# A change to a kernel

A Trainium2 kernel in Tile. Each change is traced through the code before it is run; then its result is given, and at the end why.

## The inputs

From the reference program:

~~~python
D_MODEL = 1024
BATCH = 1
SEQ = 256
DEPTH = 4
GRID_W = 64
CTX_LEN = 256
N_MIXERS = 3
N_A = (DEPTH + 2) // 3
N_B = (DEPTH + 1) // 3
N_C = DEPTH // 3
NORM_EPS = 1e-6
ROPE_BASE = 10000.0
Q_BLOCK = 128
NEG_INF = -1e30
MOD_GAIN = 0.5
A_HEADS = 8
A_Q_RANK = 512
A_KV_RANK = 256
A_NOPE = 128
A_ROPE = 64
A_VDIM = 128
A_WIDTH = A_HEADS * A_VDIM
A_IN = A_Q_RANK + A_KV_RANK + A_ROPE + A_WIDTH
B_HEADS = 16
B_KV_HEADS = 4
B_GROUP = B_HEADS // B_KV_HEADS
B_HDIM = 64
B_WINDOW = 128
B_BLOCK = 128
B_WIDTH = B_HEADS * B_HDIM
B_KVW = B_KV_HEADS * B_HDIM
B_IN = B_WIDTH + 2 * B_KVW + B_WIDTH
C_WIDTH = D_MODEL
C_ORDER = 2
C_SHORT = 3
C_BANDS = 16
C_EMB = 1 + 2 * C_BANDS
C_FFN = 64
C_TARGET = 1e-2
C_FAST = 0.3
C_SLOW = 1.5
C_MIN_DECAY = math.log(C_TARGET) / C_SLOW
C_MAX_DECAY = math.log(C_TARGET) / C_FAST
C_FILTER_GAIN = 0.1
C_IN = (C_ORDER + 1) * C_WIDTH + C_WIDTH
DEPTH_2 = 1
CHUNK = 64
D_POOL = D_MODEL // 2
POOL_WINDOWS = (2, 4, 8, 16)
D_MLSTM = D_MODEL // 2
def setup_inputs(seed=0):
    out = dict(first_inputs(seed))
    for name, value in second_inputs(seed + 1).items():
        if name != "x":
            out[name + "_2"] = value
    return out
def setup_inputs(seed=0):
    import zlib
    import numpy as np
    out = dict(_drawn_inputs(seed))
    spreads = {}
    factors = {'g_pre': 4.435,
     'g_post': 3.992,
     'a_g_q': 8.0,
     'a_g_kv': 3.86,
     'b_sink': 8.0,
     'c_conv_b': 3.661,
     'c_f_freq': 8.0,
     'b_rg_2': 15.549,
     'b_re_2': 41.656,
     'g_head_2': 4.256,
     'pool_scale_2': 3.17}
    for name, (base, spread) in spreads.items():
        noise = np.random.default_rng([zlib.crc32(name.encode()), seed]).standard_normal(out[name].shape)
        drawn = base * np.exp(spread * noise) if base else spread * noise
        out[name] = __import__('jax').numpy.asarray(drawn.astype(out[name].dtype))
    for name, factor in factors.items():
        out[name] = (out[name] * factor).astype(out[name].dtype)
    return out
~~~

## The kernel

This version passes the check below. Parts that the changes do not touch are left out, as marked.

~~~python
import math
from contextlib import ExitStack
import numpy as np
import concourse.bass as bass
import concourse.tile as tile
from concourse import mybir
from concourse._compat import with_exitstack
F32 = mybir.dt.float32
F32R = mybir.dt.float32r
BF16 = mybir.dt.bfloat16
I32 = mybir.dt.int32
AF = mybir.ActivationFunctionType
# ... lines 13 to 16 left out
P = 128
# ... lines 18 to 23 left out
_C_SIZES = [
    ("ident", 128), ("ropec", 128), ("ropes", 128), ("causal", 128),
# ... lines 26 to 35 left out
def _constants():
# ... lines 37 to 42 left out
    put("ident", np.eye(P))
# ... lines 44 to 81 left out
    zt[:33] = z.T
    deltas = np.abs(np.linspace(MIN_DECAY, MAX_DECAY, 1024, dtype=f32))
    dec = np.exp((-t * deltas).astype(f32).astype(np.float64)).astype(f32)
    dec = dec.reshape(P, 2, 1024)
    return {
        "k_const": c,
        "k_dft": np.ascontiguousarray(dft),
# ... lines 89 to 94 stand in the diff
        E = stack.enter_context
        self.pers = E(tc.tile_pool(name="pers", bufs=1))
        self.sm = E(tc.tile_pool(name="sm", bufs=4))
        self.ps = E(tc.tile_pool(name="ps", bufs=1, space=PSUM))
        self.dram = E(tc.tile_pool(name="dram", bufs=1, space=DRAM))
        self.q = []
        self.pop = 0
        self.due = 0
    def open_a(self, stack):
        tc = self.tc
        E = stack.enter_context
        self.big = E(tc.tile_pool(name="big", bufs=25))
        self.rawp = E(tc.tile_pool(name="rawp", bufs=3))
        self.wp = E(tc.tile_pool(name="wp", bufs=10))
        self.tmp = E(tc.tile_pool(name="tmp", bufs=1))
    def acc(self):
        return self.ps.tile([P, 512], F32, tag="acc", bufs=4, name="acc")
    def tp(self):
        return self.ps.tile([P, 512], F32, tag="tp", bufs=2, name="tp")
    def oo(self):
        return self.ps.tile([P, 512], F32, tag="oo", bufs=2, name="oo")
    def t2(self, dt=F32):
        return self.tmp.tile([P, 512], dt, tag="t2", bufs=6, name="t2")
    def t4(self, dt=F32):
        return self.tmp.tile([P, 1024], dt, tag="t4", bufs=3, name="t4")
    def small(self, n=8, tag="sm"):
        return self.sm.tile([P, 8], F32, tag=tag, name=tag)[:, 0:n]
    def bigrows(self, n, dt=F32, width=512):
        per = 1024 // width
        tiles = [self.big.tile([P, 1024], dt, tag="S4", name="S4") for _ in range((n + per - 1) // per)]
        return _Rows(tiles, per, width)
    def bg(self, n=1):
        for _ in range(n):
            if self.q:
                self.q.pop(0)()
    def tick(self):
        if self.due >= 1:
            self.due -= 1
            self.bg()
# ... lines 134 to 136 left out
    def setup(self):
        nc, A = self.nc, self.A
# ... lines 139 to 153 left out
        self.ident = self.const("ident")
        self.cols = self.pers.tile([P, 3, P], F32, name="cols")
        self.colsf = self.cols.rearrange("p a b -> p (a b)")
        def turn(b):
            ps = self.tp()
            nc.tensor.transpose(ps[:, 0:P], rows[:, b, :], self.ident)
            nc.vector.tensor_copy(self.cols[:, b, :], ps[:, 0:P])
        turn(2)
# ... lines 162 to 165 left out
        th = self.sm.tile([P, 16], F32, tag="cth", bufs=1, name="cth")
        nc.scalar.activation(th, cc, AF.Tanh, scale=0.5)
# ... lines 168 to 175 left out
        for s in range(2):
            for t in range(2):
                self.resid.append(self.pers.tile([P, 1024], F32, name=f"res{t}") if s
                                  else self.bigrows(1, F32, 1024).at(0))
        def rest():
# ... lines 181 to 189 left out
            turn(0)
            turn(1)
# ... lines 192 to 196 left out
            nc.scalar.activation(self.identr, self.ident, AF.Copy)
            self.selr = self.pers.tile([P, 2, P], F32R, name="selr")
            nc.scalar.activation(self.selr.rearrange("p a b -> p (a b)"), c2[:, 256:512], AF.Copy)
# ... lines 200 to 202 left out
            nc.vector.tensor_copy(self.identb, self.ident)
# ... lines 204 to 214 left out
    def split(self, hi, lo, src):
        self.nc.scalar.activation(hi, src, AF.Copy)
        self.nc.vector.tensor_tensor(lo, src, hi.bitcast(F32), op=ALU.subtract)
    def wchunk(self, apf, kt, n, scales=None):
# ... lines 219 to 221 left out
        for k0 in range(0, kt, kp):
            m = min(kp, kt - k0)
            raw = self.rawp.tile([P, 1024], F32, tag="raw", name="raw")[:, 0:m * n]
            hi = self.wp.tile([P, 1024], F32R, tag="w4", name="w4")[:, 0:m * n]
            lo = self.wp.tile([P, 1024], F32R, tag="w4", name="w4")[:, 0:m * n]
            self.due += self.pop
            src = apf(k0, m)
            dst = raw.rearrange("p (k n) -> p k n", k=m)
            if len(src.shape) == 4:
                dst = dst.rearrange("p k (h c) -> p k h c", h=src.shape[2])
                for q in range(m):
                    nc.sync.dma_start(dst[:, q], src[:, q])
            else:
                nc.sync.dma_start(dst, src)
            if scales is None:
                self.split(hi, lo, raw)
            else:
                for q in range(m):
                    sl = slice(q * n, (q + 1) * n)
                    sc = scales(k0 + q)
                    nc.scalar.activation(hi[:, sl], raw[:, sl], AF.Copy, scale=sc)
                    nc.vector.scalar_tensor_tensor(lo[:, sl], raw[:, sl], sc, hi[:, sl].bitcast(F32),
                                                   op0=ALU.mult, op1=ALU.subtract)
            for q in range(m):
                out.append((hi[:, q * n:(q + 1) * n], lo[:, q * n:(q + 1) * n]))
        return out
    def wcols(self, ap2, c0, n, kt, scales=None):
        return self.wchunk(
            lambda k0, m: ap2[k0 * P:(k0 + m) * P, c0:c0 + n].rearrange("(k p) n -> p k n", p=P), kt, n, scales)
    def mm3(self, ps, lh, ll, rh, rl, start, stop):
        mm = self.nc.tensor.matmul
        mm(ps, lh, rh, start=start, stop=False)
        mm(ps, lh, rl, start=False, stop=False)
        mm(ps, ll, rh, start=False, stop=stop)
    def projT(self, w, act, tiles, evac, n=512, view=None):
        kt = len(w)
        v = view or (lambda a: a)
        for i in range(0, len(tiles), 2):
            pair = tiles[i:i + 2]
            accs = {}
            for k0 in range(0, kt, 4):
                self.tick()
                for t in pair:
                    if k0 == 0:
                        accs[t] = self.acc()
                    for k in range(k0, min(kt, k0 + 4)):
# ... lines 268 to 270 left out
                    if k0 + 4 >= kt:
                        evac(t, accs.pop(t))
    def tileF(self, w, act, f, cols, ps, pick=None):
# ... lines 274 to 281 left out
    def projF(self, w, act, c0, c1, nf, evac, split=False):
        cols = [(c0, c1)] if not split else [(c0, (c0 + c1) // 2), ((c0 + c1) // 2, c1)]
        if split:
            accs = [self.acc() for _ in range(nf)]
# ... lines 286 to 302 left out
    def sumsq(self, src, ss):
        self.nc.scalar.activation(self.junk[:, 0:src.free_size()], src, AF.Square, accum_out=ss)
    def mods(self, l):
        nc, A = self.nc, self.A
        m = {
            "mt": self.sm.tile([P, 2, 2, 8], F32, tag="mt", bufs=2, name="mt"),
            "G": self.sm.tile([P, 2, 8], F32, tag="mG", bufs=2, name="mG"),
        }
        def load(st, ci):
            c0 = ci * 256
            st["raw"] = []
            for kh in range(2):
                raw = self.rawp.tile([P, 1024], F32, tag="rawm", bufs=2, name="rawm").rearrange("p (k n) -> p k n", k=4)
                nc.sync.dma_start(raw, A["w_mod"][l][kh * 512:(kh + 1) * 512, c0:c0 + 256]
                                  .rearrange("(k p) n -> p k n", p=P))
                st["raw"].append(raw)
            if ci >= 8:
# ... lines 320 to 322 left out
                st["g"] = g[:, 0:256], g[:, 256:512]
# ... lines 324 to 326 left out
        def multiply(st, ci):
            ps = self.oo()[:, 0:256]
            for kh in range(2):
                for g in range(4):
                    nc.tensor.matmul(ps[32 * g:32 * g + 32], self.cond[:, 4 * kh + g, :], st["raw"][kh][:, g, :],
                                     start=kh == 0, stop=kh == 1)
            if ci < 8:
                st["ev"] = self.t2()[:, 0:256]
                nc.any.tensor_copy(st["ev"], ps)
            else:
                hl = self.t2(F32R)
                st["ev"] = hl[:, 0:256], hl[:, 256:512]
                self.split(*st["ev"], ps)
        def place(st, ci):
            ev = st["ev"]
            if ci < 8:
                tp = self.tp()[:, 0:256]
                for f in range(2):
                    nc.tensor.transpose(tp[:, f * P:(f + 1) * P], ev[:, f * P:(f + 1) * P], self.ident)
                kind, k0 = 1 - ci // 4, ci % 4 * 2
                for r in range(2):
                    o = m["mt"][:, kind, r, k0:k0 + 2]
                    nc.vector.tensor_reduce(
                        o, tp.rearrange("p (f g j) -> p f g j", f=2, g=4)[:, :, :, r], axis=AX.X, op=ALU.add)
# ... lines 351 to 356 left out
            else:
                gp, bb = st["g"]
                b = self.oo()
# ... lines 360 to 367 left out
        def item(ci):
            st = {}
            return [lambda: load(st, ci), lambda: multiply(st, ci), lambda: place(st, ci)]
# ... lines 371 to 373 left out
    def tr_split(self, src, s, nk, hi, lo, mod=None):
        nc = self.nc
        c = slice(s * 256, s * 256 + 256)
        for kp in range(0, nk, 2):
            ps = self.tp()
            for kk in range(2):
                for t in range(2):
                    nc.tensor.transpose(ps[:, kk * 256 + t * P:kk * 256 + (t + 1) * P],
                                        src[t][:, (kp + kk) * P:(kp + kk + 1) * P], self.ident)
# ... lines 383 to 386 left out
            else:
# ... lines 388 to 390 left out
                for kk in range(2):
                    k = kp + kk
                    nc.scalar.activation(t3[:, kk], ps3[:, kk], AF.Identity, scale=G[:, k:k + 1],
                                         bias=0.0 if Sh is None else Sh[:, k:k + 1])
                nc.any.tensor_copy(h, t3)
                nc.vector.tensor_tensor(l, t3, h.bitcast(F32), op=ALU.subtract)
# ... lines 397 to 479 left out
    def softmax(self, S, n, scale, head=None):
# ... lines 481 to 490 left out
        nc.scalar.activation(p, S, AF.Exp, scale=scale, bias=nm, accum_out=sm)
# ... lines 492 to 499 left out
    def pT(self, p2, nk):
        nc = self.nc
        PT = self.t4().rearrange("p (k n) -> p k n", k=4)
# ... lines 503 to 511 left out
        nc.scalar.activation(th, ps, AF.Tanh, scale=0.5)
        nc.vector.scalar_tensor_tensor(dst, th, 1.0, ps, op0=ALU.add, op1=ALU.mult)
    def mla(self, l, j, hh, hl, nxt):
        nc, A = self.nc, self.A
# ... lines 516 to 518 left out
        tiles = [0, 1, 2, 3] if full else [2, 3]
        q0 = 0 if full else 256
        scale = 192.0 ** -0.5
# ... lines 522 to 576 left out
        for hg in range(0, 8, 2):
# ... lines 578 to 587 left out
            for hx in range(2):
                h = hg + hx
                for s in streams:
# ... lines 591 to 599 left out
                    PT = self.pT(p2, n // P)
# ... lines 601 to 607 left out
        for half in range(2):
# ... lines 609 to 614 left out
    def swa(self, l, hh, hl, m):
        nc, A = self.nc, self.A
        act = lambda k: (hh.at(k), hl.at(k))
        w_in = A["b_w_in"][0]
        tiles = [0, 1, 2, 3]
        gate = [None, None]
        scale = 64.0 ** -0.5
# ... lines 622 to 654 left out
        for hp in range(8):
            if hp % 2 == 0:
                wg = self.wcols(w_in, 1536 + 128 * hp, 256, 8)
# ... lines 658 to 693 left out
        for half in range(2):
# ... lines 695 to 699 left out
    def load_dft(self):
        nc = self.nc
        raw = self.t4()
# ... lines 703 to 711 left out
        nc.vector.tensor_scalar(a, ps, b, freq, op0=ALU.add, op1=ALU.mult)
# ... lines 713 to 720 left out
    def filters(self):
        nc, A = self.nc, self.A
# ... lines 723 to 731 left out
        ps = self.tp()
# ... lines 733 to 735 left out
        ps = self.tp()
# ... lines 737 to 744 left out
        def part(o, u):
# ... lines 746 to 792 left out
            def item(d):
                st = {}
# ... lines 795 to 797 left out
    def hyena(self, l, hh, hl, m):
        nc, A = self.nc, self.A
# ... lines 800 to 803 left out
        def conv_short(ps, f):
# ... lines 805 to 811 left out
            tp = self.tp()
            uv = u.rearrange("p (s j par) -> p par s j", s=2, par=2)
            for par in range(2):
                for s in range(2):
                    q = 2 * par + s
                    nc.tensor.transpose(tp[:, q * P:(q + 1) * P], uv[:, par, s], self.ident)
            return tp.rearrange("p (q c) -> p q c", q=4)
        four = lambda a: a.rearrange("p (q c) -> p q c", q=4)
        S4 = lambda dt=F32: self.bigrows(1, dt, 1024).at(0)
        wload = lambda j, u: self.wcols(A["c_w_in"][0], j * 1024 + 256 * u, 256, 8)
        both = [(0, 512)]
        def proj(w, j, u, fl, dst, cols=both):
# ... lines 824 to 826 left out
            sl = slice(fl * P, fl * P + P)
# ... lines 828 to 831 left out
        def dft(o, u, z):
            K = S4()
# ... lines 834 to 836 left out
            for d in range(2):
                sp = []
                for par in range(2):
                    ps = self.acc()
                    q = slice(par * 512, par * 512 + 512)
                    self.mm3(ps, dh[:, 2 * d + par], dl[:, 2 * d + par], z[0][:, q], z[1][:, q], True, True)
                    sp.append(ps)
                x = self.t4()
                e = self.t2()
                nc.scalar.activation(e, sp[0], AF.Copy)
                nc.vector.tensor_tensor(x[:, 0:512], e, sp[1], op=ALU.add)
                a, b = (e, sp[1]) if d == 0 else (sp[1], e)
                nc.vector.tensor_tensor(x[:, 512:1024], a, b, op=ALU.subtract)
                X.append(x)
            def prod(eng, out, x, kind):
                for q in range(2):
                    h = slice(q * 512, (q + 1) * 512)
# ... lines 854 to 856 left out
            Ys, Y2 = S4(), S4()
# ... lines 858 to 860 left out
            nc.vector.tensor_tensor(Y2, X[0], Y2, op=ALU.subtract)
# ... lines 862 to 864 left out
            for d, Y in ((0, Y2), (1, Ys)):
                for par in range(2):
                    op = ALU.add if (d == 0) == (par == 0) else ALU.subtract
                    t = self.t2()
                    nc.vector.tensor_tensor(t, Y[:, 0:512], Y[:, 512:1024], op=op)
                    hl_ = S4(F32R)
                    h_, l_ = hl_[:, 0:512], hl_[:, 512:1024]
                    self.split(h_, l_, t)
                    ab.append((h_, l_))
            return ab
        def inv(ab):
            y = [self.oo() for _ in range(2)]
# ... lines 877 to 883 left out
        z = (S4(F32R), S4(F32R))
        wg = wload(3, 0)
        gate = self.bigrows(2)
        accs = [self.acc() for _ in range(4)]
        for s in range(2):
            for i in range(4):
                self.tileF((wz, wg)[i // 2], act, i % 2, [(s * 256, s * 256 + 256)], accs[i][:, s * 256:s * 256 + 256])
        for f in range(2):
            t = conv_short(accs[f], f)
            sl = slice(f * P, f * P + P)
            self.split(four(z[0])[:, :, sl], four(z[1])[:, :, sl], t)
            self.gate2(gate.at(f), accs[2 + f])
        for u in range(4):
            if u:
                wg = wload(3, u)
                gate = self.bigrows(2)
                for f in range(2):
                    ps = self.acc()
                    self.tileF(wg, act, f, both, ps)
# ... lines 903 to 905 left out
            gx0 = S4()
# ... lines 907 to 909 left out
            z1 = (S4(F32R), S4(F32R))
            for par in range(2):
                sl = slice(par * 512, par * 512 + 512)
# ... lines 913 to 916 left out
            gx1 = S4()
# ... lines 918 to 920 left out
            if u < 3:
                wz = wload(0, u + 1)
                z = (S4(F32R), S4(F32R))
# ... lines 924 to 927 left out
            z2 = self.t4()
            for par in range(2):
                sl = slice(par * 512, par * 512 + 512)
                nc.vector.tensor_tensor(z2[:, sl], y[par], gx1[:, sl], op=ALU.mult)
            for f in range(2):
                tp = self.tp()
                for q in range(4):
                    nc.tensor.transpose(tp[:, q * P:(q + 1) * P], four(z2)[:, q, f * P:(f + 1) * P], self.ident)
                gv = gate.at(f).rearrange("p (s j par) -> p par s j", s=2, par=2)
                for par in range(2):
                    nc.vector.scalar_tensor_tensor(
                        gv[:, par], tp[:, par * 256:par * 256 + 256].rearrange("p (s j) -> p s j", s=2), 0.5,
                        gv[:, par], op0=ALU.mult, op1=ALU.mult)
            gates.append(gate)
        for half in range(2):
            oh, ol = self.bigrows(4, F32R), self.bigrows(4, F32R)
            for i in range(2):
                self.split(oh.pair(2 * i), ol.pair(2 * i), gates[2 * half + i].pair(0))
            ohl.append((oh, ol))
        self.outproj(A["c_w_out"][0], ohl, [0, 1, 2, 3], m)
    def hybrid(self):
        nc, A = self.nc, self.A
# ... lines 950 to 953 left out
        T2 = [0, 1]
# ... lines 955 to 961 left out
        bif = self.sm.tile([64, 1], F32, tag="bif", bufs=1, name="bif")
        for i in range(2):
            nc.gpsimd.dma_start(bif[32 * i:32 * i + 4], A["b_if_2"][0:1, 4 * i:4 * i + 4].rearrange("a b -> b a"))
        pif = self.oo()[0:64, 0:256]
# ... lines 966 to 992 left out
        nc.vector.scalar_tensor_tensor(a[:, 128:384], f, 0.0, e, op0=ALU.min, op1=ALU.subtract)
        F = scan(a, ALU.add)
        nc.vector.tensor_tensor(gf[0:4], ig, F, op=ALU.subtract)
# ... lines 996 to 1003 left out
        tpg = self.tp()
        for t in T2:
            nc.tensor.transpose(tpg[:, t * 64:t * 64 + 64], gf[:, t * P:(t + 1) * P], self.ident[0:64, 0:64])
        gT = self.sm.tile([P, 2, 64], F32, tag="gT", bufs=1, name="gT")
        nc.vector.tensor_copy(gT.rearrange("p a b -> p (a b)"), tpg[:, 0:128])
        en = self.sm.tile([P, 2, 4], F32, tag="en", bufs=1, name="en")
        nc.scalar.activation(en, gT[:, :, 32:36], AF.Exp, scale=-1.0)
        qk = []
        for i, nm in enumerate(("conv_q", "conv_k")):
            rows = self.bigrows(4, F32, 256)
            qk.append(rows)
            def ev(fi, ps, rows=rows, nm=nm):
                u = ps[:, 0:256]
                y = self.t2()[:, 0:256]
                nc.scalar.activation(y, u, AF.Copy, scale=self.colap(nm, 12 + fi))
# ... lines 1019 to 1026 left out
        va = [self.bigrows(1, F32, 1024).at(0)[:, 0:528].rearrange("p (h c) -> p h c", h=4) for _ in T2]
        for t in T2:
            nc.gpsimd.memset(va[t][:, :, 128:129], 1.0)
        w = self.wcols(w_in, 1536, 512, 8)
        self.projT(w, act, T2, lambda t, ps: nc.any.tensor_copy(va[t][:, :, 0:128], ps.rearrange("p (h c) -> p h c", h=4)))
        hm2 = self.bigrows(2)
        hm = [hm2.at(t) for t in T2]
        nq = self.sm.tile([P, 2, 4], F32, tag="nq", bufs=1, name="nq")
# ... lines 1035 to 1037 left out
        for hp in range(0, 4, 2):
            num = [self.oo() for _ in T2]
            for hx in range(2):
                h = hp + hx
                nb = self.tp()[:, 0:256]
                nc.tensor.matmul(nb, self.ident[0:4, h:h + 1].broadcast_to([4, P]), nM, start=True, stop=True)
                ws = []
                for si in T2:
# ... lines 1046 to 1056 left out
                    ws.append(wt)
                sl = slice(hx * 129, hx * 129 + 129)
# ... lines 1059 to 1061 left out
            for t in T2:
# ... lines 1063 to 1077 left out
        def ev_u(g, ps):
            wnd = 2 << g
            bufs = []
            for _ in range(2):
                b = self.t2()[:, 0:272]
                nc.gpsimd.memset(b[:, 0:16], 0.0)
                bufs.append(b)
            nc.vector.tensor_copy(bufs[0][:, 16:272], ps[:, 0:256])
            a, b = bufs
# ... lines 1087 to 1092 left out
            nc.vector.scalar_tensor_tensor(dd, a[:, 16:272], 1.0 / wnd, ps[:, 0:256], op0=ALU.mult, op1=ALU.subtract)
            ic = self.const("invcnt")[:, g * 16:g * 16 + wnd - 1]
            nc.vector.tensor_tensor(dd[:, 0:wnd - 1], a[:, 16:15 + wnd], ic, op=ALU.mult)
            nc.vector.tensor_tensor(dd[:, 0:wnd - 1], dd[:, 0:wnd - 1], ps[:, 0:wnd - 1], op=ALU.subtract)
            yp = self.tp()[:, 0:256]
            nc.tensor.matmul(yp, wpl[:, g], dd, start=True, stop=True)
            sc = self.colap("pool_scale", g)
            nc.scalar.activation(ypr[0].at(g), yp, AF.Copy, scale=sc)
            nc.vector.scalar_tensor_tensor(ypr[1].at(g), yp, sc, ypr[0].at(g).bitcast(F32), op0=ALU.mult, op1=ALU.subtract)
# ... lines 1102 to 1107 left out
        so = [so2.at(t) for t in T2]
        def ev_o(t, ps):
            nc.scalar.activation(so[t], ps, AF.Tanh, scale=0.5)
            nc.vector.scalar_tensor_tensor(so[t], so[t], 1.0, ghb, op0=ALU.add, op1=ALU.mult)
        w = self.wcols(w_in, 2048, 512, 8)
        self.projT(w, act, T2, ev_o)
        for t in T2:
            mv = self.sm.tile([P, 4, 2], F32, tag="mv", bufs=2, name="mv")
            for h in range(4):
                st = self.small(6, "bn")
                nc.vector.bn_stats(st, hm[t][:, h * P:(h + 1) * P])
                nc.vector.bn_aggr(mv[:, h], st)
            v = self.small(4, "ln_v")
            nc.vector.tensor_scalar(v, mv[:, :, 1], EPS, None, op0=ALU.add)
            r = self.small(4, "ln_r")
            nc.gpsimd.tensor_tensor(r, v, self.nhalf[:, 0:4], op=ALU.pow)
            for h in range(4):
                x = hm[t][:, h * P:(h + 1) * P]
                nc.vector.tensor_scalar(x, x, mv[:, h, 0:1], r[:, h:h + 1], op0=ALU.subtract, op1=ALU.mult)
# ... lines 1127 to 1132 stand in the diff
            for i, (c0, wb, br) in enumerate(((2568, "w_br_a_2", ypr), (3592, "w_br_b_2", hmr))):
                th = {}
                def ev_g(t, ps):
                    th[t] = self.t2()
                    nc.scalar.activation(th[t], ps, AF.Tanh, scale=0.5)
                def ev_y(t, ps):
                    if i == 0:
                        nc.vector.scalar_tensor_tensor(mg[t][:, sl], th[t], 1.0, ps, op0=ALU.add, op1=ALU.mult)
                    else:
                        nc.vector.scalar_tensor_tensor(th[t], th[t], 1.0, ps, op0=ALU.add, op1=ALU.mult)
                        nc.vector.tensor_tensor(mg[t][:, sl], mg[t][:, sl], th[t], op=ALU.add)
                w = self.wcols(w_in, c0 + half * 512, 512, 8)
# ... lines 1145 to 1150 stand in the diff
        nc.sync.dma_start(self.wr[:, 0:8, 0:4], A["w_rg_2"][0].rearrange("(k p) c -> p k c", p=P))
        nc.sync.dma_start(self.wr[:, 0:8, 4:36], A["w_re_2"][0].rearrange("(k p) c -> p k c", p=P))
        nc.gpsimd.dma_start(self.wr[:, 8, 0:4], A["b_rg_2"].broadcast_to([P, 4]))
        nc.gpsimd.dma_start(self.wr[:, 8, 4:36], A["b_re_2"].broadcast_to([P, 32]))
        mr = (self.bigrows(8, F32R, 256), self.bigrows(8, F32R, 256))
        self.tr_split(mg, 0, 8, *mr)
        self.ss = [self.small(2, "hy_ss") for _ in T2]
        self.h2 = [self.t4() for _ in T2]
        h2T = self.bigrows(8, F32, 256)
        self.logits = [self.oo()[:, 0:36] for _ in T2]
        for half in range(2):
            sl = slice(half * 512, half * 512 + 512)
            def ev_m(t, ps):
# ... lines 1164 to 1166 left out
                self.sumsq(res[t][:, sl], self.ss[t][:, half:half + 1])
                tp = self.tp()
                for k in range(4):
                    nc.tensor.transpose(tp[:, k * P:(k + 1) * P], a[:, k * P:(k + 1) * P], self.ident)
                dst = h2T.tiles[half].rearrange("p (k n) -> p k n", k=4)[:, :, t * P:(t + 1) * P]
                nc.any.tensor_copy(dst, tp.rearrange("p (k n) -> p k n", k=4))
                for k in range(4 * half, 4 * half + 4):
                    nc.tensor.matmul(self.logits[t], h2T.at(k)[:, t * P:(t + 1) * P], self.wr[:, k],
                                     start=k == 0, stop=k == 7)
            w = self.wcols(A["w_out_2"][0], half * 512, 512, 8)
            self.projT(w, lambda k: (mr[0].at(k), mr[1].at(k)), T2, ev_m)
    def first_max(self, src, n, oh):
        nc = self.nc
        mx = self.sm.tile([P, 2], F32, tag="fm_m", bufs=4, name="fm_m")
        nc.vector.tensor_reduce(mx, src, axis=AX.X, op=ALU.max)
        eq = self.sm.tile([P, 2, 8], F32, tag="fm_e", bufs=2, name="fm_e")[:, :, 0:n]
        nc.vector.tensor_tensor(eq, src, mx.unsqueeze(2).broadcast_to([P, 2, n]), op=ALU.is_ge)
        io = bc(self.const("iota")[:, 0:n], 2)
        nc.vector.scalar_tensor_tensor(eq, eq, -64.0, io, op0=ALU.mult, op1=ALU.add)
        ix = self.sm.tile([P, 2], F32, tag="fm_i", bufs=4, name="fm_i")
# ... lines 1187 to 1216 stand in the diff
            nc.vector.tensor_tensor(r2[:, t:t + 1], self.ss[t][:, 0:1], self.ss[t][:, 1:2], op=ALU.add)
        r = self.rstd(r2, 1024, 2)
        lg = one("lg", 2, 36)
        for t in T2:
            nc.vector.scalar_tensor_tensor(lg[:, t], self.logits[t], r[:, t:t + 1], self.wr[:, 8],
                                           op0=ALU.mult, op1=ALU.add)
        hx = []
        for t in T2:
# ... lines 1225 to 1230 stand in the diff
        og = ohg.unsqueeze(3).broadcast_to(sh4)
        gmax = self.first_max(lg[:, :, 0:4], 4, ohg)
        eg = one("eg", 2, 4)
        nc.vector.tensor_tensor(eg, lg[:, :, 0:4], gmax.unsqueeze(2).broadcast_to([P, 2, 4]), op=ALU.subtract)
        nc.scalar.activation(eg, eg, AF.Exp)
        pg = one("pg", 2)
# ... lines 1237 to 1239 left out
        Am = self.sm.tile([P, 2, 32], BF16, tag="Am", bufs=1, name="Am")
# ... lines 1241 to 1247 left out
        nc.vector.tensor_tensor(e2, m2, m1, op=ALU.subtract)
# ... lines 1249 to 1251 left out
        nc.vector.tensor_tensor(by(Am), a8.unsqueeze(2).broadcast_to(sh4), og, op=ALU.mult)
# ... lines 1253 to 1257 left out
        for t in T2:
            hi, lo = hx[t]
            nc.vector.scalar_tensor_tensor(lo, self.h2[t], r[:, t:t + 1], hi.bitcast(F32), op0=ALU.mult, op1=ALU.subtract)
        ps = self.tp()
# ... lines 1262 to 1272 left out
        nc.vector.tensor_tensor(by(W), w8.unsqueeze(2).broadcast_to(sh4), og, op=ALU.mult)
# ... lines 1274 to 1278 left out
        flag = self.sm.tile([P, 1], I32, tag="flag", bufs=1, name="flag")
# ... lines 1280 to 1282 left out
        yacc = [[self.acc() for _ in range(2)] for _ in T2]
        iot = bc(self.const("iota"), 4)
        def group(grp):
            es = slice(4 * grp, 4 * grp + 4)
            Pm = []
            for t in T2:
                p = self.t2(F32R).rearrange("p (e u s) -> p e u s", e=4, u=2)
                for u in range(2):
# ... lines 1291 to 1298 stand in the diff
                    c = slice((kp + kk) * P, (kp + kk + 1) * P)
                    for i, t in enumerate(T2):
                        for part in range(2):
                            nc.tensor.matmul(ps[:, kk * 256:kk * 256 + 256], hx[t][part][:, c],
                                             Pm[t][:, :, 0],
# ... lines 1304 to 1310 stand in the diff
                    for t in T2:
                        nc.tensor.transpose(ps[:, e * 256 + t * P:e * 256 + (t + 1) * P].bitcast(F32R),
                                            dup(t, ep + e), self.identr)
                nc.any.tensor_copy(PT[:, ep:ep + 2], ps.rearrange("p (e n) -> p e n", e=2))
            ps = self.tp()
            for e in range(4):
                for t in T2:
                    nc.tensor.matmul(ps[:, e:e + 1], dup(t, e).bitcast(F32), W[:, t, 4 * grp + e:4 * grp + e + 1],
                                     start=t == 0, stop=t == 1)
            sw = self.small(4, "sw")
# ... lines 1321 to 1381 stand in the diff
            ss = self.small(4, "fi_ss")
            for hf in range(2):
                for t in T2:
                    x = res[t][:, hf * 512:hf * 512 + 512]
                    if add:
                        nc.vector.tensor_tensor(x, x, yacc[t][hf], op=ALU.add)
                    self.sumsq(x, ss[:, 2 * t + hf:2 * t + hf + 1])
# ... lines 1389 to 1392 left out
            for t in T2:
                y = self.t4()
# ... lines 1395 to 1398 left out
        with tc.If(rv > 0):
            h2T = self.bigrows(8, F32, 256)
            for t in T2:
                a = self.t4()
                nc.vector.tensor_tensor(a, hx[t][0].bitcast(F32), hx[t][1].bitcast(F32), op=ALU.add)
                for kp in range(0, 8, 4):
                    ps = self.tp()
                    for kk in range(4):
                        nc.tensor.transpose(ps[:, kk * P:(kk + 1) * P], a[:, (kp + kk) * P:(kp + kk + 1) * P], self.ident)
                    for kk in range(4):
                        nc.vector.tensor_copy(h2T.at(kp + kk)[:, t * P:(t + 1) * P], ps[:, kk * P:(kk + 1) * P])
            with tc.For_i(0, 32, 1) as e:
                wc = self.sm.tile([P, 2], F32, tag="wc", bufs=2, name="wc")
                nc.sync.dma_start(wc, wov_d[:, :, bass.ds(e, 1)].rearrange("p t o -> p (t o)"))
                ld = lambda src, k0, n: src[bass.ds(e, 1), k0 * P:(k0 + n) * P, :].rearrange("o (k p) n -> p (o k) n", p=P)
                g, u, d = [], [], []
                for i in range(4):
                    for lst, src in ((g, wg_), (u, wu_)):
                        s = S4().rearrange("p (k n) -> p k n", k=2)
                        nc.sync.dma_start(s, ld(src, 2 * i, 2))
                        lst += [s[:, 0], s[:, 1]]
                for i in range(4):
                    s = S4().rearrange("p (k n) -> p k n", k=1)
                    nc.sync.dma_start(s, ld(wd_, i, 1))
                    d.append(s[:, 0])
                for t in T2:
                    pg_, pu_ = self.acc(), self.acc()
                    for k in range(8):
                        lx = h2T.at(k)[:, t * P:(t + 1) * P]
                        nc.tensor.matmul(pg_, lx, g[k], start=k == 0, stop=k == 7)
                        nc.tensor.matmul(pu_, lx, u[k], start=k == 0, stop=k == 7)
                    sg = self.t2()
                    nc.scalar.activation(sg, pg_, AF.Silu)
                    nc.vector.tensor_tensor(sg, sg, pu_, op=ALU.mult)
                    ps = self.tp()
                    for k in range(4):
                        nc.tensor.transpose(ps[:, k * P:(k + 1) * P], sg[:, k * P:(k + 1) * P], self.ident)
                    hT = self.t2()
                    nc.vector.tensor_copy(hT, ps)
                    for hf in range(2):
                        dn = self.oo()
                        for k in range(4):
                            nc.tensor.matmul(dn, hT[:, k * P:(k + 1) * P], d[k][:, hf * 512:hf * 512 + 512],
                                             start=k == 0, stop=k == 3)
                        x = res[t][:, hf * 512:hf * 512 + 512]
                        nc.vector.scalar_tensor_tensor(x, dn, wc[:, t:t + 1], x, op0=ALU.mult, op1=ALU.add)
            final(False)
    def run(self, out):
# ... lines 1447 to 1454 left out
        for l in range(4):
# ... lines 1456 to 1462 left out
            self.pop, self.due = 1, 0
# ... lines 1464 to 1472 left out
def skewed(items):
    n = max(len(i) for i in items)
    def turn(j):
        for s in range(n - 1, -1, -1):
            if 0 <= j - s < len(items):
                items[j - s][s]()
    return [lambda j=j: turn(j) for j in range(len(items) + n - 1)]
class _Rows:
    def __init__(self, tiles, per, width):
        self.tiles, self.per, self.width = tiles, per, width
    def at(self, r):
        o = r % self.per * self.width
        return self.tiles[r // self.per][:, o:o + self.width]
    def pair(self, r):
        o = r % self.per
        return self.tiles[r // self.per].rearrange("p (k n) -> p k n", n=self.width)[:, o:o + 2]
# ... lines 1489 to 1497 left out
_INS = [
# ... lines 1499 to 1502 left out
    "w_re_2", "b_re_2", "w_e_gate_2", "w_e_up_2", "w_e_down_2", "g_final_2",
]
_OUTS = [((1, 256, 1024), "float32")]
def kernel(**inputs):
# ... lines 1507 to 1510 left out
    for name, a in [(n, inputs[n]) for n in _INS] + list(_constants().items()):
        a = np.ascontiguousarray(a)
        arrays[f"in_{name}_dram"] = a
        names.append(name)
        args.append(nc.dram_tensor(f"in_{name}_dram", a.shape, mybir.dt.from_np(a.dtype), kind="ExternalInput").ap())
    outs = []
    for i, (shape, dtype) in enumerate(_OUTS):
        dt = mybir.dt.from_np(np.dtype(dtype))
        outs.append(nc.dram_tensor(f"out_{i}_dram", shape, dt, kind="ExternalOutput").ap())
# ... lines 1520 to 1523 left out
~~~

## The check

Each version is built for the chip and then run in the instruction-level simulator with its race detector on. The run must end, and the outputs must be finite and agree with the reference within bounds. A version can fail by a data race, a semaphore race, a deadlock, NaN or inf, wrong values, a read of memory that it has not written, or a refusal by the build. The simulator fills memory that was never written with NaN and refuses most reads of bytes that still belong to an earlier tile. Tile gives a tile its slot at its first write; tiles of one tag take their slots in the order in which the code first writes them, while other ready work may be reordered; a deadlock over slots is found when the kernel is built.

## Change 1, to the kernel above

~~~diff
--- before.py
+++ after.py
@@ -89,6 +89,7 @@
         "k_z": zt,
         "k_dec": np.ascontiguousarray(dec),
     }
+EXPERT_TAGS = ["S4"] * 10 + ["rawm"] * 2 + ["S4"] * 8 + ["raw"] * 3 + ["w4"] * 10 + ["S4"] * 2
 class _Builder:
     def __init__(self, tc, A, stack):
         self.tc, self.nc, self.A = tc, tc.nc, A
@@ -1127,6 +1128,8 @@
             nc.vector.scalar_tensor_tensor(hm[t], hm[t], 0.5, so[t], op0=ALU.mult, op1=ALU.mult)
         hmr = (self.bigrows(4, F32R, 256), self.bigrows(4, F32R, 256))
         self.tr_split(hm, 0, 4, *hmr)
+        self.xw = []
+        self.q += [lambda: self.more_experts(1)] * 12 + [lambda: self.more_experts(2)] * 4
         mg = [self.t4() for _ in T2]
         for half in range(2):
             sl = slice(half * 512, half * 512 + 512)
@@ -1145,6 +1148,7 @@
                 self.projT(w, act, T2, ev_g)
                 w = self.wcols(A[wb][0], half * 512, 512, 4)
                 self.projT(w, lambda k: (br[0].at(k), br[1].at(k)), T2, ev_y)
+        self.bg(max(0, len(self.q) - 4))
         gf = self.bigrows(1, F32, 1024).at(0)
         nc.gpsimd.dma_start(gf, A["g_ffn_2"].broadcast_to([P, 1024]))
         self.wr = self.t2()[:, 0:324].rearrange("p (k c) -> p k c", k=9)
@@ -1187,30 +1191,28 @@
         nc.vector.tensor_reduce(ix, eq, axis=AX.X, op=ALU.min)
         nc.vector.tensor_tensor(oh, eq, ix.unsqueeze(2).broadcast_to([P, 2, n]), op=ALU.is_equal)
         return mx
+    def more_experts(self, n):
+        for _ in range(n):
+            p = len(self.xw)
+            if p == 32 * 12:
+                return
+            tag = EXPERT_TAGS[p % len(EXPERT_TAGS)]
+            pool, bufs = {"S4": (self.big, 25), "w4": (self.wp, 10), "raw": (self.rawp, 3), "rawm": (self.rawp, 2)}[tag]
+            a = pool.tile([P, 1024], F32, tag=tag, bufs=bufs, name=tag)
+            e, i = divmod(p, 12)
+            if i < 8:
+                src = self.A[("w_e_gate_2", "w_e_up_2")[i % 2]][0, e, (i // 2) * 256:(i // 2) * 256 + 256, :]
+                self.nc.sync.dma_start(a.rearrange("p (k n) -> p k n", k=2), src.rearrange("(k p) n -> p k n", p=P))
+            else:
+                self.nc.sync.dma_start(a, self.A["w_e_down_2"][0, e, (i - 8) * P:(i - 7) * P, :])
+            self.xw.append(a)
     def moe(self, out):
         nc, A, tc = self.nc, self.A, self.tc
         T2 = [0, 1]
         res = self.resid[2:4]
         S4 = lambda dt=F32: self.bigrows(1, dt, 1024).at(0)
         wg_, wu_, wd_ = (A[n][0] for n in ("w_e_gate_2", "w_e_up_2", "w_e_down_2"))
-        def pieces(e):
-            g, u, d = [], [], []
-            spots = [S4() for _ in range(6)]
-            spots += [self.wp.tile([P, 1024], F32, tag="w4", name="w4") for _ in range(4)]
-            spots.append(self.rawp.tile([P, 1024], F32, tag="raw", name="raw"))
-            spots.append(self.rawp.tile([P, 1024], F32, tag="rawm", bufs=2, name="rawm"))
-            at = lambda src, k0, n: src[e, k0 * P:(k0 + n) * P, :].rearrange("(k p) n -> p k n", p=P)
-            for i in range(4):
-                for lst, src, o in ((g, wg_, 0), (u, wu_, 4)):
-                    s = spots[o + i].rearrange("p (k n) -> p k n", k=2)
-                    nc.sync.dma_start(s, at(src, 2 * i, 2))
-                    lst += [s[:, 0], s[:, 1]]
-            for i in range(4):
-                s = spots[8 + i]
-                nc.sync.dma_start(s, wd_[e, i * P:(i + 1) * P, :])
-                d.append(s)
-            return g, u, d
-        ready = [pieces(0), pieces(1)]
+        self.more_experts(33 - len(self.xw))
         one = lambda tag, *sh: self.sm.tile([P, *sh], F32, tag=tag, bufs=1, name=tag)
         r2 = one("r2", 2)
         for t in T2:
@@ -1225,6 +1227,7 @@
             hi, lo = S4(F32R), S4(F32R)
             nc.scalar.activation(hi, self.h2[t], AF.Copy, scale=r[:, t:t + 1])
             hx.append((hi, lo))
+        self.more_experts(2)
         sh4 = [P, 2, 4, 8]
         by = lambda a: a.rearrange("p t (g e) -> p t g e", g=4)
         ohg = one("ohg", 2, 4)
@@ -1291,8 +1294,7 @@
                     nc.vector.tensor_tensor(p[:, :, u], pos[:, t, es].unsqueeze(2).broadcast_to([P, 4, 64]), iot,
                                             op=ALU.is_equal)
                 Pm.append(p)
-            spot = lambda dt: self.t4(dt) if grp % 2 == 0 else S4(dt)
-            xg = _Rows([spot(F32), spot(F32)], 4, 256)
+            xg = _Rows([self.t4(), self.t4()], 4, 256)
             for kp in range(0, 8, 2):
                 ps = self.tp()
                 for kk in range(2):
@@ -1304,7 +1306,7 @@
                                              start=i == 0 and part == 0, stop=i == 1 and part == 1)
                 nc.any.tensor_copy(xg.pair(kp), ps.rearrange("p (k n) -> p k n", k=2))
             dup = lambda t, e: Pm[t][:, e].rearrange("p u s -> p (u s)")
-            PT = spot(F32R).rearrange("p (e n) -> p e n", e=4)
+            PT = (S4 if grp % 2 else self.t4)(F32R).rearrange("p (e n) -> p e n", e=4)
             for ep in range(0, 4, 2):
                 ps = self.tp()
                 for e in range(2):
@@ -1321,61 +1323,59 @@
             nc.vector.tensor_copy(sw, ps[:, 0:4])
             return xg, PT, sw
         def up(ge):
-            grp, e = ge // 4, ge % 4
-            st = live[ge] = {"g": groups[grp], "d": ready[ge][2]}
-            xg = groups[grp][0]
-            wg, wu, _ = ready[ge]
+            xg, PT, sw = groups[ge // 4]
+            e = ge % 4
+            w = self.xw[12 * ge:12 * ge + 12]
             gu = self.oo()
             for k in range(8):
+                if k in (0, 2, 4) and live:
+                    live[0][0]()
+                    del live[0][0]
+                    if not live[0]:
+                        del live[0]
                 lx = xg.at(k)[:, e * 64:e * 64 + 64]
-                nc.tensor.matmul(gu[0:64], lx, wg[k], start=k == 0, stop=k == 7)
-                nc.tensor.matmul(gu[64:128], lx, wu[k], start=k == 0, stop=k == 7)
+                for half in range(2):
+                    nc.tensor.matmul(gu[64 * half:64 * half + 64], lx, w[k // 2 * 2 + half][:, k % 2 * 512:k % 2 * 512 + 512],
+                                     start=k == 0, stop=k == 7)
             sg = self.t2()
             nc.scalar.activation(sg[0:64], gu[0:64], AF.Silu)
             nc.vector.tensor_tensor(sg[0:64], sg[0:64], gu[64:128], op=ALU.mult)
-            st["sg"] = sg
-        def down(ge):
-            st = live[ge]
-            sg, wd, sw, e = st["sg"], st["d"], st["g"][2], ge % 4
-            ps = self.tp()
-            for k in range(4):
-                nc.tensor.transpose(ps[:, k * 64:k * 64 + 64], sg[0:64, k * P:(k + 1) * P], self.ident[0:64, 0:64])
-            hT = self.t2()[:, 0:256]
-            nc.vector.tensor_copy(hT, ps[:, 0:256])
-            dn = self.oo()
-            for k in range(4):
+            st = {}
+            def turn():
+                ps = self.tp()
+                for k in range(4):
+                    nc.tensor.transpose(ps[:, k * 64:k * 64 + 64], sg[0:64, k * P:(k + 1) * P], self.ident[0:64, 0:64])
+                st["h"] = self.t2()[:, 0:256]
+                nc.vector.tensor_copy(st["h"], ps[:, 0:256])
+            def down():
+                dn = self.oo()
+                for k in range(4):
+                    for hf in range(2):
+                        nc.tensor.matmul(dn[64 * hf:64 * hf + 64], st["h"][:, k * 64:k * 64 + 64],
+                                         w[8 + k][:, hf * 512:hf * 512 + 512], start=k == 0, stop=k == 3)
+                st["yb"] = []
                 for hf in range(2):
-                    nc.tensor.matmul(dn[64 * hf:64 * hf + 64], hT[:, k * 64:k * 64 + 64],
-                                     wd[k][:, hf * 512:hf * 512 + 512], start=k == 0, stop=k == 3)
-            st["yb"] = []
-            for hf in range(2):
-                yb = self.t2(F32R)
-                a = slice(64 * hf, 64 * hf + 64)
-                b = slice(64 - 64 * hf, 128 - 64 * hf)
-                nc.scalar.activation(yb[a], dn[a], AF.Copy, scale=sw[a, e:e + 1])
-                nc.vector.scalar_tensor_tensor(yb[b], dn[a], sw[a, e:e + 1], yb[a].bitcast(F32),
-                                               op0=ALU.mult, op1=ALU.subtract)
-                st["yb"].append(yb)
-        def scatter(ge):
-            st = live.pop(ge)
-            PT = st["g"][1]
-            for hf in range(2):
-                for t in T2:
-                    nc.tensor.matmul(yacc[t][hf], PT[:, ge % 4, t * P:(t + 1) * P], st["yb"][hf],
-                                     start=ge == 0, stop=ge == 31)
-        groups, live = [group(0)], {}
-        ready.append(pieces(2))
-        for ge in range(34):
-            if ge < 32:
-                up(ge)
-                if ge + 3 < 32:
-                    ready.append(pieces(ge + 3))
-                if ge % 4 == 2 and ge < 28:
-                    groups.append(group(ge // 4 + 1))
-            if 1 <= ge <= 32:
-                down(ge - 1)
-            if ge >= 2:
-                scatter(ge - 2)
+                    yb = self.t2(F32R)
+                    a = slice(64 * hf, 64 * hf + 64)
+                    b = slice(64 - 64 * hf, 128 - 64 * hf)
+                    nc.scalar.activation(yb[a], dn[a], AF.Copy, scale=sw[a, e:e + 1])
+                    nc.vector.scalar_tensor_tensor(yb[b], dn[a], sw[a, e:e + 1], yb[a].bitcast(F32),
+                                                   op0=ALU.mult, op1=ALU.subtract)
+                    st["yb"].append(yb)
+            def scatter():
+                for hf in range(2):
+                    for t in T2:
+                        nc.tensor.matmul(yacc[t][hf], PT[:, e, t * P:(t + 1) * P], st["yb"][hf],
+                                         start=ge == 0, stop=ge == 31)
+            return [turn, down, scatter]
+        groups, live = [group(0)], []
+        for ge in range(32):
+            live.append(up(ge))
+            self.more_experts(12)
+            if ge % 4 == 3 and ge < 31:
+                groups.append(group(ge // 4 + 1))
+        for f in live[0]:
+            f()
         gl = S4()
         nc.gpsimd.dma_start(gl, A["g_final_2"].rearrange("(a n) -> a n", a=1).broadcast_to([P, 1024]))
         def final(add):
~~~

### Trace

1. Hunks in order.
 - `EXPERT_TAGS`: 10 S4, 2 rawm, 8 S4, 3 raw, 10 w4, 2 S4, which is 35 entries, 20 of them S4.
 - `self.xw` and 16 queue items (12 of one piece, 4 of two) placed after `tr_split(hm, ...)`; tags S4 and rawm.
 - `self.bg(max(0, len(self.q) - 4))` before `gf`.
 - `more_experts`: one [P, 1024] F32 tile and one sync DMA per piece; 12 pieces per expert, 384 in all.
 - `pieces`/`ready` replaced by `self.more_experts(33 - len(self.xw))`, then `more_experts(2)` after `hx`.
 - `xg` is always two t4 tiles; `PT` is S4 for odd groups and t4 for even ones.
 - `up`/`down`/`scatter` become an `up` that returns three closures, run at k = 0, 2, 4 of the next `up`; the next group is opened after `ge % 4 == 3`, behind `more_experts(12)`.

2. Piece shapes and indices. For i < 8 the source is 256 rows of gate (i even) or up (i odd), viewed as k = 2 by 512. The reader uses `w[k // 2 * 2 + half][:, k % 2 * 512:k % 2 * 512 + 512]`. At k = 0, w[0] and w[1] first half; at k = 5, w[4] and w[5] second half, rows 640 to 767; at k = 7, w[6] and w[7] second half. These match rows (i // 2) * 256. The down pieces are w[8 + k], 128 rows each. Indexing holds, and each piece is written by its own DMA before use.

3. Are names and legality sound? `self.A` is used as `self.A` elsewhere, and pools `big`, `wp`, `rawp` have bufs 25, 10, 3, with rawm at 2 as before. The gate, up and down matmul operands stay F32 in SBUF with output in PSUM halves at partitions 0 and 64, as the removed lines did. The closures bind `sg`, `w`, `PT`, `e` and `ge` as locals of `up`, so nothing is late-bound. `live` at ge = 0 is empty; at ge = 1 it holds one list, emptied at k = 4 and deleted. At the end `for f in live[0]` runs expert 31's three closures with `stop=ge == 31`. The order of accumulation starts at expert 0 and ends at 31.

4. Does the early prefetch in `hybrid` fit S4? The queued 20 pieces are indices 0 to 19: 18 S4 and 2 rawm. Beside them near the end stand `mr` (8 rows of width 256 twice, 4 tiles), `gf` (1) and `h2T` (2): 18 + 4 + 1 + 2 = 25. The older tiles (`hmr` and the like) finish without needing any expert piece, so their slots come back. How far the queue is drained by ticks depends partly on left-out lines, but the top-up to 33 covers any shortfall. Pieces 20 to 32 are raw and w4 only, behind the last `wchunk`. Then `hx` takes 4 S4 after `mr` and `h2T` end, and pieces 33 and 34 take 2: 20 + 4 = 24. No cycle appears here.

5. t4, three slots. group(0) takes two for `xg` and one for `PT`. group(1) follows up(3), the last reader of the first `xg`; its `xg` takes those two slots while PT0 stays for scatter(3). group(2) finds PT0 freed by scatter(3) in up(4). So t4 does not lock.

6. Now S4 around group(1). Before the loop 35 pieces exist, 0 to 34. Trips ge = 0 to 3 each add 12, so when `groups.append(group(1))` is traced, pieces 0 to 82 stand ahead of it. `PT = (S4 if grp % 2 else self.t4)(F32R)` is an S4 tile for grp = 1, so its first write comes after all S4 pieces up to 82 in tag order.

7. Which pieces can be released by then? up(3) reads 36 to 43, and its closure slots at k = 0, 2, 4 run expert 2's turn, down and scatter, freeing up to 35. Expert 3's down pieces 44 to 47 are read only by `down` of expert 3, which is traced inside up(4) at k = 2.
 Live S4 with 44 to 47 held: 44 % 35 = 9 is S4; 45 and 46 give 10 and 11, rawm; 47 gives 12, S4. That is 2. Pieces 48 to 82 are one full cycle of 35, hence 20 S4. `hx` holds 4, since every later `group` reads `hx[t][part]`. The sum is 2 + 20 + 4 = 26, against 25 slots.
 So piece 82 (82 % 35 = 12, S4) gets no slot until 44 or 47 is freed by down(3), and PT of group 1 stands behind piece 82.

8. Can down(3) run before PT is written? It needs `st["h"]` from turn(3), which begins with `ps = self.tp()`. The tp tag has 2 slots. Within group(1) the order of tp tiles is four for `xg`, two for PT's transposes (A for ep = 0, B for ep = 2), one for `sw`, and only then turn(3) in up(4).
 A is released by `nc.any.tensor_copy(PT[:, ep:ep+2], ...)`, which waits for PT's slot; B likewise. With A and B held, `sw`'s tile cannot take a slot, and turn(3) is behind `sw` in the tag's first-write order.

9. The cycle: PT of group 1 waits behind piece 82; piece 82 waits for a slot of piece 44 or 47; those wait for down(3); down(3) waits for turn(3); turn(3) waits for `sw`'s tp tile; that waits for the copy of A into PT. Could reordering of other ready work break it? Every link is a slot or a first-write order inside one tag, or a data dependence, so engine choice and timing do not change it. Could another S4 tile be free? `hx` is needed through group 7, and pieces 48 and on belong to experts 4 and later, whose `up` needs `xg` of group 1 and comes after turn(3) at its k = 0. Even if up(4)'s own matmuls at k = 0 and 1 ran ahead, its pieces 48 to 55 could be released only after k = 7, whose `gu` pairs lie behind expert 3's closures.

10. Is the last point in step 9 too strong? The matmuls of up(4) do not depend on turn(3) as data, so reordering on TensorE must be considered. up(4)'s `gu` takes an oo slot, 2 in all, and is first written after turn(3) but before down(3)'s `dn`; it reads group 1's `xg`, which is ready. If the scheduler lets those independent matmuls pass the blocked tp work, 48 to 55 could free slots, and the chain would break. The Trainium skill's PSUM page states that MATMULs start and complete in program order, but that order is the one scheduled. So this is the only escape, and it needs work of a later expert to overtake a stuck queue.

11. Does the escape last? At group(3), pieces up to 35 + 144 - 1 = 178 precede PT. Held: 140 to 143 (indices 0 to 3, all S4), plus 20 and 4, giving 28. Three S4 pieces then wait ahead of PT, and only the same overtaking could release them. The failure thus returns in harder form.

12. Weighing. Indexing, shapes and accumulation flags hold. The slot demand at group(1), 26 S4 tiles ahead of PT with 25 slots, closes a loop through tp, doubtful only if later matmuls overtake. The forecast is a deadlock over slots found at the build.

Verdict before the run: it deadlocks (chance of passing: 17 in 100).

### Result

The version deadlocked.

~~~text
DeadlockException: Deadlock detected!
Tile tp_15799 (needed by I-15800, InstMatmult from kernel.py::1320) is waiting for a slot of tag 'tp' (without tag= or offset=, a tile's tag is its name) of pool 'ps' (bufs=2); all of that tag's slots are held by tp_15787, tp_15793.
Tile S4_15732 (needed by I-15733, InstDMACopy from kernel.py::1207) is waiting for a slot of tag 'S4' (without tag= or offset=, a tile's tag is its name) of pool 'big' (bufs=25); all of that tag's slots are held by S4_13212, S4_13213, S4_13215, S4_13216, S4_15522, S4_15524, S4_15526, S4_15646, S4_15648, S4_15650, S4_15652, S4_15654, S4_15656, S4_15658, S4_15660, S4_15662, S4_15664, S4_15666, S4_15714, S4_15720, S4_15722, S4_15724, S4_15726, S4_15728, S4_15730.
Tile raw_15858 (needed by I-15859, InstDMACopy from kernel.py::1205) is waiting for a slot of tag 'raw' (without tag= or offset=, a tile's tag is its name) of pool 'rawp' (bufs=3); all of that tag's slots are held by raw_15574, raw_15736, raw_15856.
Tile w4_15872 (needed by I-15873, InstDMACopy from kernel.py::1205) is waiting for a slot of tag 'w4' (without tag= or offset=, a tile's tag is its name) of pool 'wp' (bufs=10); all of that tag's slots are held by w4_15592, w4_15594, w4_15596, w4_15644, w4_15860, w4_15862, w4_15864, w4_15866, w4_15868, w4_15870.
If the tiles on a line above must be live at the same time, raise bufs= for their tag or give some of them another tag.
  line 1520, in kernel: with tile.TileContext(nc) as tc:
~~~

## Trying a fix

Steps 8 to 10 found this cycle: tp_15787 and tp_15793 are A and B, tp_15799 is `sw`, S4_15732 is piece 368, ahead of `group(7)`'s `PT`. Step 10's escape frees expert 28's gate and up pieces, all raw and w4, no S4. `PT` must be written before that trip's twelve pieces.

~~~diff
--- before.py
+++ after.py
@@ -1372,7 +1372,7 @@
         for ge in range(32):
             live.append(up(ge))
-            self.more_experts(12)
             if ge % 4 == 3 and ge < 31:
                 groups.append(group(ge // 4 + 1))
+            self.more_experts(12)
         for f in live[0]:
             f()
~~~

With the group first, the S4 tiles live ahead of and including `PT` number at most 17, 23, 23 and 19 for groups 1, 3, 5 and 7, against 25, so no overtaking is needed. Later, `up` and the pending down need at most 16 pieces plus `hx` and one `PT`, 21 in all. The remaining risk is a race or wrong value that the build failure hid, or a slot wait resting on left-out lines; both look small. Chance of passing: 86 in 100.

The patched version passed the check.

The run confirms that the swap ends the deadlock and uncovers no second fault; it does not test the slot counts singly, and the patched version was not run on a chip. The patch cures the fault. On the seven trips that open a group it gives up tracing the twelve prefetches ahead of that group. "`PT` must be written before that trip's twelve pieces" is too strong: ahead of piece 367 would do.

## Why change 1 failed

Within a tag, slots go in first-write order, so a tile whose write frees the slots ahead of it must fit beside all that is held there; the check states that order. Before the change no down piece lay in S4. Ahead of an odd group stood three experts' six S4 pieces and `hx`; with that group's two `xg` tiles and `PT` that made 18 + 4 + 3 = 25, exactly the slots. After the change, `hx`, expert 27's down pieces 332 to 334 and the twenty S4 pieces among 348 to 369 make 4 + 3 + 20 = 27 ahead of group 7's `PT`.

On a chip. The build stops while the instructions are being ordered, so no program exists and nothing reaches a chip.

The trace in hindsight. The mechanism in steps 6 to 8 decided it, but at the wrong group. Step 9's "engine choice and timing do not change it" and "lie behind expert 3's closures" are false as barriers: at group 1, up(4) can overtake and frees seven S4 of 48 to 55, so 26 becomes 19. For the same reason step 7's "gets no slot until 44 or 47 is freed by down(3)" and step 9's "piece 82 waits for a slot of piece 44 or 47" are false. Step 9's "could be released only after k = 7" is false too, since 48 and 49 are last read at k = 1. Step 11's "The failure thus returns in harder form" is false for group 3: up(12) frees six, 28 becomes 22, and PT fits. Step 12 blames "group(1)"; the held tiles fit only group 7. Group 5 needs 24 plus PT, exactly 25. Step 10's doubt is settled: raw 336, 337 and w4 338 to 343 are gone from the held lists, so up(28) did overtake, and it could free no S4 slot. Step 4 rested partly on left-out lines.

To carry over. When prefetched tiles share a tag with a tile that the current work must write, count the slots ahead of that write at every trip where the tag pattern's phase differs, subtracting what ready work can still release.
